# A change to a kernel

A Trainium2 kernel in raw Bass. Each change is traced through the code before it is run; then its result is given, and at the end why.

## The inputs

From the reference program:

~~~python
D_MODEL = 1024
BATCH = 1
SEQ = 256
DEPTH = 1
HEAD_DIM = 64
DIL_GROUPS = ((128, 1), (512, 4), (2048, 16))
N_DIL_GROUPS = 3
A_HEADS_PER_GROUP = 4
A_HEADS = N_DIL_GROUPS * A_HEADS_PER_GROUP
A_WIDTH = A_HEADS * HEAD_DIM
A_OUT = A_HEADS_PER_GROUP * HEAD_DIM
SB_HEADS = 8
SB_WIDTH = SB_HEADS * HEAD_DIM
BLOCK = 128
ROPE_THETA = 10000.0
MEM_LEN = 256
X_HEADS = 4
X_HEAD_DIM = 128
X_WIDTH = X_HEADS * X_HEAD_DIM
D_FF = ((8 * D_MODEL // 3 + 127) // 128) * 128
CONV_WIDTH = 3
EPS = 1e-6
IN_COLS = 3 * A_WIDTH + 3 * SB_WIDTH + 2 * D_MODEL
DEPTH_2 = 2
CHUNK = 64
D_POOL = D_MODEL // 4
POOL_WINDOWS = (2, 4, 8, 16)
N_POOL_GROUPS = len(POOL_WINDOWS)
POOL_GROUP = D_POOL // N_POOL_GROUPS
D_GMLP = 3 * D_MODEL // 8
GMLP_HEADS = 4
GMLP_HEAD_DIM = D_GMLP // GMLP_HEADS
GMLP_BLOCK = 128
D_CONV = D_MODEL - D_POOL - D_GMLP
CONV_WIDTH_2 = 31
D_MIX = D_POOL + D_GMLP + D_CONV
D_IN = D_POOL + 2 * D_GMLP + 2 * D_CONV
D_FF_2 = 2816
N_EXPERTS = 8
TOP_K = 2
def setup_inputs(seed=0):
    out = dict(first_inputs(seed))
    for name, value in second_inputs(seed + 1).items():
        if name != "x":
            out[name + "_2"] = value
    return out
def setup_inputs(seed=0):
    import zlib
    import numpy as np
    out = dict(_drawn_inputs(seed))
    spreads = {}
    factors = {'b_gate': 8.0,
     'ln_x_g': 4.219,
     'ln_mem_g': 7.967,
     'ln_ffn_g': 6.452,
     'conv_b': 8.0,
     'gm_norm_g_2': 3.542,
     'conv_ln_b_2': 3.648,
     'conv_pw_b_2': 2.989}
    for name, (base, spread) in spreads.items():
        noise = np.random.default_rng([zlib.crc32(name.encode()), seed]).standard_normal(out[name].shape)
        drawn = base * np.exp(spread * noise) if base else spread * noise
        out[name] = __import__('jax').numpy.asarray(drawn.astype(out[name].dtype))
    for name, factor in factors.items():
        out[name] = (out[name] * factor).astype(out[name].dtype)
    return out
~~~

## The kernel

This version passes the check below. Parts that the changes do not touch are left out, as marked.

~~~python
from contextlib import ExitStack
import numpy as np
import concourse.bass as bass
from concourse import mybir
F = mybir.dt.float32
FR = mybir.dt.float32r
I32 = mybir.dt.int32
ALU = mybir.AluOpType
ACT = mybir.ActivationFunctionType
AX = mybir.AxisListType.X
CAP = 128
NEG = -1.0e30
# ... lines 13 to 32 left out
def shape_constants(cap):
# ... lines 34 to 48 left out
    for g, dil in enumerate((1, 4, 16)):
        for b, (tb, sb) in enumerate(((0, 0), (1, 0), (1, 1))):
# ... lines 51 to 58 left out
    for k, win in enumerate((2, 4, 8, 16)):
# ... lines 60 to 74 left out
        self.sem, self.n, self.items, self.seen = sem, 0, [], {}
# ... lines 76 to 85 left out
    def op(self, fn, *waits, inc=True):
        self.wait(*waits)
        if inc:
            self.n += 1
            self.items.append(lambda e: fn(e).then_inc(self.sem, 1))
        else:
            self.items.append(fn)
        return (self.sem, self.n)
# ... lines 94 to 113 left out
        self.aps, self.free, self.order, self.at = banks, [[] for _ in banks], list(range(len(banks))), 0
    def use(self, order):
        self.order, self.at = list(order), 0
    def take(self):
        b = self.order[self.at % len(self.order)]
        self.at += 1
        return b
def program(nc, x, mem, consts, w, out, cap):
    ctx = ExitStack()
    with ctx:
        def sem(name):
            return ctx.enter_context(nc.semaphore(name))
        def at(name, shape, off, dt=F):
# ... lines 127 to 148 left out
        sm = at("sm", [128, 256], b0 + 3 * KB)
        ph = b0 + 4 * KB
        ident, ones = cb[:, 0:128], cb[:, 128:256]
        banks = [ctx.enter_context(nc.psum_tensor(f"bank{i}", [128, 512], F)) for i in range(8)]
        ps = Banks(banks)
        pe, act, dve, pool, sp = (Queue(sem(n)) for n in ("s_pe", "s_act", "s_dve", "s_pool", "s_sp"))
# ... lines 155 to 172 left out
        def rows(ap, k0, kc, n0, n):
            return ap[k0 * 128:(k0 + kc) * 128, n0:n0 + n].rearrange("(c p) n -> p c n", p=128)
        def add(key, ap, k0, kc, n0, n):
            plan.append((key, rows(ap, k0, kc, n0, n), kc, n))
        def add_wstat(key, ap, n0, n1):
            for c in range(n0, n1, 256):
                add(key, ap, 0, 8, c, 256)
        def add_tstat(key, ap, n0, n):
            for k in (0, 4):
                add(key, ap, k, 4, n0, n)
# ... lines 183 to 246 left out
        class Weights:
            def __init__(self):
                self.slots = [(r, Count(sem(f"s_raw{i}")), []) for i, r in enumerate(raw)]
                self.more = []
                self.sent = self.split = self.taken = 0
# ... lines 252 to 261 left out
            def grow(self, tensors, fenced):
                for i, r in enumerate(tensors):
# ... lines 264 to 266 left out
            def send(self):
# ... lines 268 to 272 left out
                key, src, kc, cols = plan[n]
# ... lines 274 to 276 left out
                if key == "mc":
# ... lines 278 to 290 left out
            def do_split(self):
                n = self.split
                key, src, kc, cols = plan[n]
# ... lines 294 to 311 left out
                self.split += 1
                self.send()
            def take(self, key, depth=None):
                n = self.taken
                if depth is None:
                    depth = 3 if first_wide - 3 <= n < first_moe else 2
                assert plan[n][0] == key, (plan[n][0], key, n)
                while self.split <= min(n + depth, self.limit - 1):
                    self.do_split()
                self.taken += 1
                kc, cols = plan[n][2], plan[n][3]
                v = [t[:, 0:kc * cols].rearrange("p (c n) -> p c n", n=cols)
                     for t in (splitH[self.buffer(n)], splitL[self.buffer(n)])]
                return v[0], v[1], self.ready[n], n
            def release(self, n, tok):
                self.released[n] = [tok]
            def ahead(self, depth=2):
                while self.split <= min(self.taken + depth, self.limit - 1):
# ... lines 330 to 338 left out
        def chunks_of(product, kcs, by, ready, *waits):
            if by is None or not pe.news([by[b] for _, b in kcs]):
                def f(e):
                    for q, (a, b) in enumerate(kcs):
# ... lines 343 to 345 left out
            for q, (a, b) in enumerate(kcs):
                t = pe.op(lambda e, q=q, a=a, b=b: product(e, q, a, b), ready, by[b], *waits)
            return t
        def wstat(W_, o, nH, nL, m, kcs, start, stop, *waits, by=None):
            H, L, ready, _ = W_
            def product(e, q, a, b):
                return mm3(e, o, H[:, a, m * 128:(m + 1) * 128], L[:, a, m * 128:(m + 1) * 128],
                           nH[:, b, :], nL[:, b, :], start and q == 0, stop and q == len(kcs) - 1)
            return chunks_of(product, kcs, by, ready, *waits)
        def tstat(W_, o, nH, nL, tb, kcs, cols, start, stop, *waits, by=None):
            H, L, ready, _ = W_
            def product(e, q, a, b):
                return mm3(e, o, nH[:, b, tb * 128:(tb + 1) * 128], nL[:, b, tb * 128:(tb + 1) * 128],
                           H[:, a, cols[0]:cols[1]], L[:, a, cols[0]:cols[1]],
                           start and q == 0, stop and q == len(kcs) - 1)
            return chunks_of(product, kcs, by, ready, *waits)
# ... lines 362 to 391 left out
        def square_sums(src, junk, width, c0, c1, d, eps, tb, *waits):
            half = width // 2
            for h, c in enumerate((c0, c1)):
# ... lines 395 to 402 left out
        def stat(q, slot, tb):
            return sm[:, 32 * q + slot + tb:32 * q + slot + tb + 1]
        def rstd_of(src, junk, width, slot, *waits):
# ... lines 406 to 408 left out
            return sm[:, slot:slot + 2], newton(cols, [f() for f in sums])
# ... lines 410 to 429 left out
        def norm_cols(scr, ts, gname, g0, H, L, *waits, ks=range(8)):
            got = []
            for k in ks:
# ... lines 433 to 439 left out
                g = split_from_psum(H[:, k, :], L[:, k, :], banks[b][:, 0:256], t, *waits,
# ... lines 441 to 444 left out
        def norm_T(src, scr, gname, g0, H, L, slot, *waits):
            ts = norm_rows(src, scr, slot, *waits)
            got = norm_cols(scr, ts, gname, g0, H, L, *waits)
# ... lines 448 to 456 left out
        tzero = pool.op(lambda e: e.memset(sm[:, 250:252], 0.0))
# ... lines 458 to 472 left out
        W = Weights()
# ... lines 474 to 516 left out
        all8 = [(k, k) for k in range(8)]
        def evac(dst, src, *waits, eng=act):
            if eng is act:
                return act.op(lambda e: e.activation(dst, src, ACT.Copy), *waits)
            return dve.op(lambda e: e.tensor_copy(dst, src), *waits)
# ... lines 522 to 537 left out
        for unit in range(12):
# ... lines 539 to 541 left out
            t = wstat(Wt, banks[b][:, 0:256], nAH, nAL, unit % 2, all8, True, True, ps.free[b], by=nx)
# ... lines 543 to 559 left out
        def v_proj(key, ncols, dst, nH, nL, ndy):
            bb = [ps.take(), ps.take()]
            for s in range(2):
                Wt = W.take(key)
# ... lines 564 to 571 left out
        def put(dstf, toks):
            def g(tb, src, t):
                toks.append(evac(dstf(tb), src, t))
# ... lines 575 to 579 left out
        Wt = W.take("va2")
        for tb in range(2):
            b = ps.take()
            t = tstat(Wt, banks[b][:, 0:256], nAH, nAL, tb, all8, (0, 256), True, True, ps.free[b])
            va_t.append(evac(vA[:, tb, 512:768], banks[b][:, 0:256], t))
# ... lines 585 to 588 left out
        def fill_b():
            for s in range(4):
                Wt = W.take("qkb")
                for m in range(2):
                    u = 2 * s + m
                    b = ps.take()
                    t = wstat(Wt, banks[b][:, 0:256], nAH, nAL, m, all8, True, True, ps.free[b])
                    dst = (qB if u < 4 else kB)[:, u % 4, :]
                    qkb_t[u] = evac(dst, banks[b][:, 0:256], t)
# ... lines 598 to 601 left out
            for s in range(2):
                Wt = W.take("xk")
                for m in range(2):
                    u = 2 * s + m
                    b = ps.take()
                    t = wstat(Wt, banks[b][:, 0:256], nBH, nBL, m, all8, True, True, nm, ps.free[b])
                    xk_t[u] = evac(kX[:, u, :], banks[b][:, 0:256], t)
# ... lines 609 to 615 left out
        def attn_a():
# ... lines 617 to 619 left out
            for i in range(len(its) + 2):
                if i < len(its):
                    j, tb = its[i]
                    W_ = 128 * (tb + 1)
# ... lines 624 to 654 left out
                    mx, zz, rz = (sm[:, 16 + 4 * (i % 2) + q:17 + 4 * (i % 2) + q] for q in range(3))
# ... lines 656 to 659 left out
                if 1 <= i <= len(its):
# ... lines 661 to 673 left out
                    for y_, b in enumerate(bk):
                        n = min(4, nblk - 4 * y_) * 128
                        ev.append(evac(Pt[:, 512 * y_:512 * y_ + n], banks[b][:, 0:n], t, st.get(("v", q - 2))))
                        ps.free[b] = [ev[-1]]
                    st[("t", q)] = ev
                if i >= 2:
# ... lines 680 to 683 left out
                    def f(e, Pt=Pt, j=j, tb=tb, b=b):
                        blocks = [(g, sb) for g in range(3) for sb in range(tb + 1)]
                        for x_, (g, sb) in enumerate(blocks):
# ... lines 687 to 776 left out
        def fill_gates():
            for s in range(4):
                for q, key in enumerate(("ga", "gb")):
                    Wt = W.take(key)
                    for m in range(2):
                        u = 2 * s + m
                        b = ps.take()
                        t = wstat(Wt, banks[b][:, 0:256], nAH, nAL, m, all8, True, True, ps.free[b])
# ... lines 785 to 799 left out
        Wt = W.take("bra")
        for u in range(8):
            b = bankA[u // 2]
            t = wstat(Wt, banks[b][:, 256 * (u % 2):256 * (u % 2) + 256], yTH, yTL, u, [(0, 0), (1, 1)], True, True,
# ... lines 804 to 807 left out
        for s in range(4):
# ... lines 809 to 811 left out
            for m in range(2):
                t = wstat(Wt, banks[b][:, 256 * m:256 * m + 256], yTH, yTL, 2 * (s % 2) + m,
# ... lines 814 to 819 left out
            for q, (c, tc) in enumerate(((bankA[s], tA[2 * s + 1]), (b, t))):
# ... lines 821 to 834 left out
        def down(Wt, nH, nL, kcs, start, stop, *waits, by=None, acc=(0, 1, 2, 3)):
            got = []
            for i, b in enumerate(acc):
                half = i % 2
                got.append(tstat(Wt, banks[b][:, :], nH, nL, i // 2, kcs, (512 * half, 512 * half + 512),
                                 start, stop, ps.free[b] if start else None, *waits, by=by))
            return got
        def add_down(t, acc=(0, 1, 2, 3)):
            done = ([], [])
            for i, b in enumerate(acc):
# ... lines 845 to 847 left out
                                                                                 ALU.add), t[i]))
                ps.free[b] = [done[i // 2][-1]]
            return done
        class Rows:
            def __init__(self, slot):
                self.slot, self.last = slot, {}
            def added(self, i, t):
                tb, h = i // 2, i % 2
                self.last[i] = act.op(lambda e: e.activation(
                    scr[:, tb, 512 * h:512 * h + 512], X[:, tb, 512 * h:512 * h + 512], ACT.Square,
                    accum_out=stat(3 + h, self.slot, tb)), t)
            def half_sums(self, slot, last, eps):
                t = []
                for tb in range(2):
                    c0, c1, d = (stat(q, slot, tb) for q in (3, 4, 5))
                    t.append(dve.op(lambda e, c0=c0: e.tensor_scalar(c0, c0, -0.5 / 1024, -0.5 * eps, ALU.mult,
                                                                     ALU.add), last[2 * tb]))
                for tb in range(2):
                    c0, c1, d = (stat(q, slot, tb) for q in (3, 4, 5))
                    t[tb] = dve.op(lambda e, c0=c0, c1=c1, d=d: e.scalar_tensor_tensor(
                        d, c1, -0.5 / 1024, c0, ALU.mult, ALU.add), t[tb], last[2 * tb + 1])
                return t
            def finish(self, tpe):
                t = newton([[stat(q, self.slot, tb) for q in (0, 5, 6)] for tb in range(2)],
                           self.half_sums(self.slot, self.last, EPS))
                return sm[:, self.slot:self.slot + 2], t
        class Lazy:
            def __init__(self, gcol, H, L, rows, home, table):
                self.gcol, self.H, self.L, self.rows, self.table = gcol, H, L, rows, table
                self.R = self.D = None
                if home is not None:
                    self.R = at(f"R{len(norm_r)}", [128, 256], home)
                    self.D = at(f"D{len(norm_r)}", [128, 2, 128], home + KB)
                norm_r.append(None)
                self.n = [None] * 8
            def turn(self, k, b):
                def f(e):
                    for tb in range(2):
                        last = e.transpose(banks[b][:, tb * 128:tb * 128 + 128],
                                           X[:, tb, k * 128:(k + 1) * 128], ident)
                    return last
                self.tp = pe.op(f, self.tx[0][k // 4], self.tx[1][k // 4], ps.free[b])
                return self.tp
            def split(self, k, b, t):
                self.n[k] = split_from_psum(self.H[:, k, :], self.L[:, k, :], banks[b][:, 0:256], t,
                                            scale=self.gcol(k))
                ps.free[b] = self.n[k]
            def last_slab(self, Wt, nH, nL, kcs, *waits, by=None, acc=(0, 1, 2, 3), spare=(4, 5, 6, 7)):
                self.tx = ([None, None], [None, None])
                self.acc, self.spare = acc, spare
                def bank(i):
                    h = i % 2
                    return tstat(Wt, banks[acc[i]][:, :], nH, nL, i // 2, kcs, (512 * h, 512 * h + 512),
                                 False, True, *waits, by=by)
                def add(i, t):
                    xs = X[:, i // 2, 512 * (i % 2):512 * (i % 2) + 512]
                    d = dve.op(lambda e: e.tensor_tensor(xs, xs, banks[acc[i]][:, :], ALU.add), t)
                    ps.free[acc[i]] = [d]
                    self.tx[i // 2][i % 2] = d
                    return d
# ... lines 908 to 913 stand in the diff
                W.release(Wt[3], t3)
# ... lines 915 to 934 stand in the diff
                    wstat(Wt, banks[bk[m]][:, 0:256], nH, nL, m, all8[:4], True, False, ps.free[bk[m]], by=self.n)
                self.later()
                tt = [wstat(Wt, banks[bk[m]][:, 0:256], nH, nL, m, all8[4:], False, True, by=self.n)
                      for m in range(2)]
                W.release(Wt[3], tt[1])
                return tt
            def spread(self):
                R, D, td = self.R, self.D, self.td
                b = ps.take()
                def f(e):
                    for tb in range(2):
                        last = e.matmul(banks[b][:, 128 * tb:128 * tb + 128], ones, D[:, tb, :],
                                        start=True, stop=True)
                    return last
                t = pe.op(f, td, ps.free[b])
# ... lines 950 to 957 stand in the diff
                                by=self.n))
                W.release(Wt[3], tt[1])
                return tt
            def scaled(self, dst, src, *waits):
                return dve.op(lambda e: e.tensor_tensor(dst, src, self.R[:, :], ALU.mult), self.tR, *waits)
        def gain(name, g0):
            return lambda k: pcol(name, g0 + k)
        acc_wo = (4, 6, 5, 7)
        lz = Lazy(gain("ln_x_g", 0), nAH, nAL, Rows(0), ph + 50 * KB, ACT.Exp)
        for s in range(4):
            Wt = W.take("wo", 2 if s == 3 else 3)
            kcs = [(0, 2 * s), (1, 2 * s + 1)]
            if s < 3:
                t = down(Wt, mixH, mixL, kcs, s == 0, False, by=n1, acc=acc_wo)
                W.release(Wt[3], t[3])
            else:
                lz.last_slab(Wt, mixH, mixL, kcs, by=n1, acc=acc_wo, spare=(0, 1, 2, 3))
        ps.use([4, 5, 6, 7, 0, 1, 2, 3])
        q_t = {}
        tt = []
        bk = [ps.take() for _ in range(4)]
        tt += lz.first_pair(W.take("xq", 1), bk[0:2])
        tt += lz.second_pair(W.take("xq", 1), bk[2:4])
        for u in range(4):
            q_t[u] = lz.scaled(qB[:, u, :], banks[bk[u]][:, 0:256], tt[u])
            ps.free[bk[u]] = [q_t[u]]
        ps.use(range(8))
        st = {}
        XS = 128.0 ** -0.5
        o_t = []
        mixd = [mixed[2], mixed[3]]
        for i in range(4 + 2):
            if i < 4:
                b = ps.take()
                def f(e, b=b, i=i):
                    for tb in range(2):
                        last = e.matmul(banks[b][:, 256 * tb:256 * tb + 256], qB[:, i, tb * 128:tb * 128 + 128],
                                        kX[:, i, :], start=True, stop=True)
                    return last
                t = pe.op(f, q_t[i], xk_t[i], ps.free[b])
                S = SC[i % 2]
                mx = sm[:, 32 + 8 * (i % 2):34 + 8 * (i % 2)]
                zz = sm[:, 34 + 8 * (i % 2):36 + 8 * (i % 2)]
                t = dve.op(lambda e, b=b, mx=mx: e.tensor_reduce(
                    mx, banks[b][:, :].rearrange("p (t m) -> p t m", t=2), AX, ALU.max), t, mixd,
                    st.get(("t", i - 2)))
                t = dve.op(lambda e, mx=mx: e.tensor_scalar(mx, mx, -XS, None, ALU.mult), t)
                ta = [act.op(lambda e, b=b, S=S, tb=tb, mx=mx, zz=zz: e.activation(
                    S[:, 256 * tb:256 * tb + 256], banks[b][:, 256 * tb:256 * tb + 256], ACT.Exp,
                    bias=mx[:, tb:tb + 1], scale=XS, accum_out=zz[:, tb:tb + 1]), t, mixd,
                    st.get(("t", i - 2))) for tb in range(2)]
                ps.free[b] = list(ta)
                t = dve.op(lambda e, zz=zz: e.reciprocal(zz, zz), ta)
                st[i] = [dve.op(lambda e, S=S, tb=tb, zz=zz: e.tensor_scalar(
                    S[:, 256 * tb:256 * tb + 256], S[:, 256 * tb:256 * tb + 256], zz[:, tb:tb + 1], None,
                    ALU.mult), t) for tb in range(2)]
            if 1 <= i <= 4:
                q = i - 1
                b = ps.take()
                def f(e, b=b, q=q):
# ... lines 1018 to 1024 left out
                st[("e", q)] = evac(PT[q % 2][:, 0:512], banks[b][:, :], t, st.get(("v", q - 2)), mixd)
# ... lines 1026 to 1040 left out
        for s in range(2):
            Wt = W.take("xo", 3 - s)
            kcs = [(0, 2 * s), (1, 2 * s + 1)]
            if s < 1:
                t = down(Wt, yTH, yTL, kcs, True, False, by=o_t)
                W.release(Wt[3], t[3])
            else:
# ... lines 1048 to 1050 left out
                lz.last_slab(Wt, yTH, yTL, kcs, by=o_t)
# ... lines 1052 to 1058 left out
        wsT = at("wsT", [128, 4, 128], ph + 25 * KB)
# ... lines 1060 to 1065 left out
        sq = at("sq", [128, 3, 256], ph + 45 * KB)
        rs = at("rs", [128, 2, 256], ph + 48 * KB)
        sgc = at("sgc", [128, 3, 256], ph + 56 * KB)
        py = at("py", [128, 2, 256], ph + 59 * KB)
        at_rows = at("at_rows", [128, 2, 256], ph + 61 * KB)
        diag = at("diag", [128, 31, 128], base + 112 * KB)
        rt = at("rt", [128, 8, 8], ph + 72 * KB)
        rtH = at("rtH", [128, 8, 8], ph + 72 * KB + 256, FR)
        rtL = at("rtL", [128, 8, 8], ph + 72 * KB + 512, FR)
        c2 = at("c2", [128, 328], ph + 73 * KB)
        def row_load(dst, vec, n, *waits):
            return load(dst, vec.rearrange("(a n) -> a n", a=1).broadcast_to([128, n]), *waits)
        def layer_loads(l, *waits):
            a = [row_load(gmrow[:, :], w["gm_norm_g_2"][l], 384, *waits),
                 load(wsr[:, :, :], w["gm_ws_2"][l].rearrange("h i j -> i h j"), *waits),
                 load(pww[:, :, :], w["conv_pw_w_2"][l].rearrange("(c p) n -> p c n", p=128), *waits)]
            for q in range(2):
                a.append(load(plw[64 * q:64 * q + 64, :, :],
                              w["pool_w_2"][l].rearrange("(c q) i j -> q i c j", q=2)[q], *waits))
            return a
        hz = pool.op(lambda e: e.memset(hc[:, :, 0:32], 0.0), tx)
        got = {}
        def first_loads():
            got["grow"] = row_load(grow[:, :], w["ln_f_g"], 1024, tx)
            got["band"] = cload(band[:, :, :].rearrange("p g t -> p (g t)"), "band", "band")
            got["layer"] = layer_loads(0, tx)
        up = [[at(f"up{q}{m}", [128, 256], ph + (39 + 2 * q + m) * KB) for m in range(2)] for q in range(2)]
        fb = [at(f"fb{i}", [128, 2, 256], ph + 60 * KB + 2 * KB * i) for i in range(6)]
        CW = PCOL["conv_w"]
        def ffn(lz, conv, nxt, loads):
            hfree = {i: None for i in range(4)}
            gfree = {0: None, 1: None}
            hT = {}
            t = None
            nn = []
            ps.use([0, 2, 1, 3, 4])
            for i in range(12):
                if i == 1:
                    down_banks()
                if i == 3:
                    loads()
                if i < 11:
                    G, V, Y = fb[i % 2], fb[2 + i % 2], fb[4 + i % 2]
                    ev = {}
                    early = []
                    if i == 0:
                        bk = [ps.take() for _ in range(4)]
                        early.append((bk[0:2], lz.first_pair(W.take("ug", 1), bk[0:2])))
                        Wt = W.take("uv", 1)
                        if conv:
                            ps.use([4, 5, 6, 7])
                            ts = unit_rows(X, scr, lz.r, lz.tr)
                            def left():
                                nn.extend(norm_cols(scr, ts, "ln_ffn_g", 0, nAH, nAL, ks=range(4))[0])
                                W.ahead(1)
                            early.append((bk[2:4], lz.second_pair(Wt, bk[2:4], left)))
                            nn.extend(norm_cols(scr, ts, "ln_ffn_g", 0, nAH, nAL, ks=range(4, 8))[0])
                        else:
                            early.append((bk[2:4], lz.second_pair(Wt, bk[2:4])))
                            nn.extend(lz.n)
                    for which, key in enumerate(("ug", "uv")):
# ... lines 1127 to 1133 stand in the diff
                            W.release(Wt[3], tt[1])
                        if not conv:
                            ev[which] = []
                            for m in range(2):
                                src = up[which][m][:, :]
                                tq = lz.scaled(src, banks[bk[m]][:, 0:256], tt[m], ev[0] if which else gfree[i % 2])
                                ps.free[bk[m]] = [tq]
                                if which == 0:
                                    tq = act.op(lambda e, G=G, m=m, src=src: e.activation(G[:, m, :], src, ACT.Silu),
                                                tq, gfree[i % 2])
                                else:
                                    tq = dve.op(lambda e, G=G, Y=Y, m=m, src=src: e.tensor_tensor(Y[:, m, :], G[:, m, :], src, ALU.mult),
                                                tq, ev[0], gfree[i % 2])
                                ev[which].append(tq)
                            continue
                        D = (G, V)[which]
                        last = []
                        for m in range(2):
                            ch = 22 * which + 2 * i + m
                            src, tq = banks[bk[m]][:, 0:256], tt[m]
                            if i == 0:
                                src = up[which][m][:, :]
                                tq = lz.scaled(src, banks[bk[m]][:, 0:256], tt[m])
                                ps.free[bk[m]] = [tq]
                            wc = [prm[:, CW + 44 * k + ch:CW + 44 * k + ch + 1] for k in range(3)]
                            ta = act.op(lambda e, D=D, m=m, src=src, wc=wc, ch=ch: e.activation(
                                D[:, m, :], src, ACT.Identity, bias=pcol("conv_b", ch), scale=wc[2]),
                                tq, gfree[i % 2])
                            tb_ = dve.op(lambda e, D=D, m=m, src=src, wc=wc: e.scalar_tensor_tensor(
                                D[:, m, 1:256], src[:, 0:255], wc[1], D[:, m, 1:256], ALU.mult, ALU.add), ta)
                            last.append(dve.op(lambda e, D=D, m=m, src=src, wc=wc: e.scalar_tensor_tensor(
                                D[:, m, 2:256], src[:, 0:254], wc[0], D[:, m, 2:256], ALU.mult, ALU.add), tb_))
                            if i > 0:
                                ps.free[bk[m]] = [last[-1]]
                        if which == 0:
                            ev[0] = act.op(lambda e, G=G: e.activation(G[:, :, :], G[:, :, :], ACT.Silu), last)
                        else:
                            ev[1] = dve.op(lambda e, G=G, V=V, Y=Y: e.tensor_tensor(
                                Y[:, :, :], G[:, :, :], V[:, :, :], ALU.mult), last, ev[0], gfree[i % 2])
                    h = RBH[:, 512 * (i % 4):512 * (i % 4) + 512]
                    l = RBL[:, 512 * (i % 4):512 * (i % 4) + 512]
                    yf = Y[:, :, :].rearrange("p m t -> p (m t)")
                    ta = act.op(lambda e, h=h, yf=yf: e.activation(h, yf, ACT.Copy), ev[1], hfree[i % 4])
                    tl = dve.op(lambda e, h=h, l=l, yf=yf: e.tensor_tensor(l, yf, h.bitcast(F), ALU.subtract), ta)
                    gfree[i % 2] = [ta, tl]
                    hT[i] = ([ta, tl], h.rearrange("p (m t) -> p m t", m=2), l.rearrange("p (m t) -> p m t", m=2))
                if i > 0:
                    q = i - 1
                    rdy, h, l = hT[q]
                    Wt = W.take("ud", 2 if q == 10 else 3)
                    if q == 10:
                        nxt.last_slab(Wt, h, l, [(0, 0), (1, 1)], rdy)
                    else:
                        t = down(Wt, h, l, [(0, 0), (1, 1)], q == 0, False, rdy)
                        W.release(Wt[3], t[3])
                        hfree[q % 4] = [t[3]]
            return nxt.tx
        gg = sm[:, 240:248]
        xg = at("xg", [128, 2, 1024], ph + 60 * KB)
        junk2 = at("junk2", [128, 2, 1024], ph + 12 * KB)
        class BothRows(Rows):
# ... lines 1195 to 1202 left out
            def added(self, i, t):
                Rows.added(self, i, t)
                self.tx[i] = t
                if i == 3:
                    self.gained(0)
                    self.gained(2)
            def finish(self, tpe):
# ... lines 1210 to 1218 left out
                return sm[:, 2:4], newton([[stat(q, 2, tb) for q in (0, 5, 6)] for tb in range(2)], t)
# ... lines 1220 to 1224 left out
        both = BothRows(0)
        both.tx, both.tg, both.last2 = {}, {}, {}
# ... lines 1227 to 1229 left out
        nxt = Lazy(lambda k: gg[:, k:k + 1], nAH, nAL, both, ph + 70 * KB, ACT.Sigmoid)
        tx = ffn(lz, True, nxt, first_loads)
        lz, ll, lcn = nxt, got["layer"], got["band"]
        def mixers(l, lz, ll, tx, nxt):
            ndy = lz.n
            ps.use([0, 2, 1, 3, 4])
            dwc = PCOL["conv_dw_w_2"] + 93 * l
            for k in range(31):
                tdiag = pool.op(lambda e, k=k: e.tensor_scalar(
                    diag[:, k, :], ident, prm[:, dwc + 3 * k:dwc + 3 * k + 1], None, ALU.mult), tx)
            th = {}
            tc = {}
            def tap(u, k):
                return hc[:, u, 2 + k:258 + k], prm[:, dwc + u + 3 * k:dwc + u + 3 * k + 1]
            def taps():
                t = {}
                for k in range(31):
                    for u in (1, 2):
                        o = co[:, u, :]
                        v, wk = tap(u, k)
                        if k == 0:
                            t[u] = dve.op(lambda e, o=o, v=v, wk=wk, u=u: e.tensor_scalar(
                                o, v, wk, pcol("conv_dw_b_2", 3 * l + u), ALU.mult, ALU.add), th[u])
                        else:
                            t[u] = dve.op(lambda e, o=o, v=v, wk=wk: e.scalar_tensor_tensor(
                                o, v, wk, o, ALU.mult, ALU.add), t[u])
                        tc[u] = t[u]
                        yield
            dve_taps = taps()
            def some_taps(n):
                for _ in range(n):
                    next(dve_taps, None)
            def glu(u, bk, tt):
                t = lz.scaled(sgc[:, u, :], banks[bk[1]][:, 0:256], tt[1])
                ps.free[bk[1]] = [t]
                t = act.op(lambda e: e.activation(sgc[:, u, :], sgc[:, u, :], ACT.Sigmoid), t)
                t = lz.scaled(sgc[:, u, :], sgc[:, u, :], t)
                th[u] = dve.op(lambda e: e.tensor_tensor(hc[:, u, 32:288], banks[bk[0]][:, 0:256], sgc[:, u, :],
                                                         ALU.mult), tt[0], t, hz)
                ps.free[bk[0]] = [th[u]]
            bk = [ps.take() for _ in range(4)]
            tt = lz.first_pair(W.take("mc", 1), bk[0:2])
            tt += lz.second_pair(W.take("mc", 1), bk[2:4])
            ps.use([4, 5, 6, 7, 0, 2, 1, 3])
            glu(1, bk[0:2], tt[0:2])
            glu(2, bk[2:4], tt[2:4])
            some_taps(6)
            Wt = W.take("mc")
            bk = [ps.take(), ps.take()]
            tt = [wstat(Wt, banks[bk[m]][:, 0:256], nAH, nAL, m, all8, True, True, ps.free[bk[m]], by=ndy)
                  for m in range(2)]
            W.release(Wt[3], tt[1])
            some_taps(6)
            glu(0, bk, tt)
            act.op(lambda e: e.activation(sm[:, 250:251], sm[:, 251:252], ACT.Silu), tzero)
            if l == 0:
                lz.rows.residual()
            b = ps.take()
            def f(e, b=b):
                for h in range(4):
                    last = e.transpose(banks[b][:, h * 128:(h + 1) * 128], wsr[:, h, :], ident)
# ... lines 1291 to 1300 stand in the diff
                                       t, lz.tr[tb]))
                    return toks[-1]
                return g
            tv = []
            for _ in v_proj("mv", 384, put_r(lambda tb: vn[:, tb, :], tv), nAH, nAL, ndy):
                some_taps(5)
            r, tr = rstd_of(vn, yg, 384, 4, tv)
            tvn = [dve.op(lambda e, tb=tb: e.scalar_tensor_tensor(vn[:, tb, :], vn[:, tb, :], r[:, tb:tb + 1],
                                                                  gmrow[:, :], ALU.mult, ALU.mult), tr, ll)
                   for tb in range(2)]
            tu = []
            for _ in v_proj("mu", 384, put_r(lambda tb: uu[:, tb, :], tu), nAH, nAL, ndy):
                some_taps(5)
            ps.use(range(4, 8))
            Wt = W.take("ma")
            ta = []
            row = put_r(lambda tb: at_rows[:, tb, :], ta)
            for tb in range(2):
                b = ps.take()
                t = tstat(Wt, banks[b][:, 0:256], nAH, nAL, tb, all8, (0, 256), True, True, ps.free[b])
                ps.free[b] = [row(tb, banks[b][:, 0:256], t)]
            W.release(Wt[3], t)
            some_taps(6)
            catH, catL = nBH, nBL
            cat = {}
            pooled = []
            for m in range(2):
                b = ps.take()
                def f(e, b=b, m=m):
                    for q in range(2):
                        o, g = banks[b][64 * q:64 * q + 64, :], 2 * m + q
                        e.matmul(o[:, 0:256], at_rows[:, 0, 64 * g:64 * g + 64], band[:, g, 0:256],
                                 start=True, stop=False)
                        last = e.matmul(o[:, 128:256], at_rows[:, 1, 64 * g:64 * g + 64], band[:, g, 256:384],
                                        start=False, stop=True)
                    return last
                tband = pe.op(f, ta, lcn, ps.free[b])
                pooled.append(evac(py[:, m, :], banks[b][:, 0:256], tband))
                ps.free[b] = [pooled[m]]
            tz = []
            for tb in range(2):
                b = ps.take()
                def f(e, b=b, tb=tb):
                    for h in range(4):
                        last = e.matmul(banks[b][:, 96 * h:96 * h + 96], wsT[:, h, :],
                                        vn[:, tb, 96 * h:96 * h + 96], start=True, stop=True)
                    return last
                t = pe.op(f, tw, tvn, ps.free[b])
                for h in range(4):
                    t2 = dve.op(lambda e, b=b, tb=tb, h=h: e.scalar_tensor_tensor(
                        yg[:, tb, 96 * h:96 * h + 96], banks[b][:, 96 * h:96 * h + 96],
                        pcol("gm_b_2", 4 * l + h), uu[:, tb, 96 * h:96 * h + 96], ALU.add, ALU.mult), t, tu, tr)
                ps.free[b] = [t2]
                tz.append(t2)
            W.ahead(3)
            b = ps.take()
            def f(e, b=b):
                for k in range(31):
                    last = e.matmul(banks[b][:, 0:256], diag[:, k, :], hc[:, 0, 2 + k:258 + k],
# ... lines 1360 to 1366 stand in the diff
            for m in range(2):
                b = ps.take()
                def f(e, b=b, m=m):
                    for q in range(2):
                        last = e.matmul(banks[b][64 * q:64 * q + 64, 0:256], plw[64 * q:64 * q + 64, m, :],
                                        py[64 * q:64 * q + 64, m, :], start=True, stop=True)
                    return last
                t = pe.op(f, pooled[m], ll, ps.free[b])
                cat[m] = split_from_psum(catH[:, m, :], catL[:, m, :], banks[b][:, 0:256], t, tcv,
                                         scale=pcol("pool_scale_2", 2 * l + m))
                ps.free[b] = cat[m]
            for u in range(3):
                b = ps.take()
                def f(e, b=b, u=u):
                    for tb in range(2):
                        last = e.transpose(banks[b][:, 128 * tb:128 * tb + 128],
                                           yg[:, tb, 128 * u:128 * u + 128], ident)
                    return last
                t = pe.op(f, tz, ps.free[b])
                cat[2 + u] = split_from_psum(catH[:, 2 + u, :], catL[:, 2 + u, :], banks[b][:, 0:256], t, tcv)
                ps.free[b] = cat[2 + u]
            some_taps(100)
            INV = 1.0 / 384
            def colsum(src, *waits):
                b = ps.take()
                def f(e):
                    for u in range(3):
                        last = e.matmul(banks[b][:, 0:256], ones, src[:, u, :], start=(u == 0), stop=(u == 2))
                    return last
                return b, pe.op(f, ps.free[b], *waits)
            Wt = W.take("mo", 0)
            down(Wt, catH, catL, [(0, 0), (1, 1)], True, False, by=cat)
            W.release(Wt[3], pe.now())
            Wt = W.take("mo", 0)
            down(Wt, catH, catL, [(0, 2)], False, False, by=cat)
            b, t = colsum(co, list(tc.values()))
            down(Wt, catH, catL, [(1, 3)], False, False, by=cat)
            W.release(Wt[3], pe.now())
            td = []
            for u in range(3):
                t1 = dve.op(lambda e, u=u, b=b: e.scalar_tensor_tensor(
                    dd[:, u, :], banks[b][:, 0:256], -INV, co[:, u, :], ALU.mult, ALU.add), t)
                td.append(act.op(lambda e, u=u: e.activation(sq[:, u, :], dd[:, u, :], ACT.Square), t1))
            ps.free[b] = [t1]
            b = ps.take()
            def f(e, b=b):
                for tb in range(2):
                    for u in range(3):
                        last = e.matmul(banks[b][:, 2 * tb:2 * tb + 2], sq[:, u, 128 * tb:128 * tb + 128],
                                        ones[:, 0:2], start=(u == 0), stop=(u == 2))
                return last
            t = pe.op(f, td, ps.free[b])
            Wt = W.take("mo", 0)
            down(Wt, catH, catL, [(0, 4)], False, False, by=cat)
            t = [dve.op(lambda e, b=b, tb=tb: e.tensor_scalar(
                stat(5, 8, tb), banks[b][:, 2 * tb:2 * tb + 1], -0.5 * INV, -0.5 * EPS, ALU.mult, ALU.add), t)
                for tb in range(2)]
            ps.free[b] = t
            t = newton([[stat(q, 8, tb) for q in (0, 5, 6)] for tb in range(2)], list(t))
            t = [dve.op(lambda e, tb=tb: e.tensor_scalar(rs[:, tb, 0:128], ident, stat(0, 8, tb), None, ALU.mult),
                        t[tb]) for tb in range(2)]
# ... lines 1428 to 1463 left out
            down(Wt, catH, catL, [(1, 5)], False, False, by=cat)
            W.release(Wt[3], pe.now())
            Wt = W.take("mo", 2)
            nxt.last_slab(Wt, catH, catL, [(0, 6), (1, 7)], by=cat)
# ... lines 1468 to 1502 left out
        iota, before, tie, eidx = c2[:, 0:128], c2[:, 128:256], c2[:, 256:320], c2[:, 320:328]
# ... lines 1504 to 1518 left out
        ps.free[b] = [t]
# ... lines 1520 to 1530 left out
        L = rr[:, 0:16].rearrange("p (t e) -> p t e", t=2)
# ... lines 1532 to 1542 left out
        ps.free[b] = t
        lj = L.unsqueeze(2).broadcast_to([128, 2, 8, 8])
        le = L.unsqueeze(3).broadcast_to([128, 2, 8, 8])
# ... lines 1546 to 1561 left out
        t = dve.op(lambda e: e.tensor_reduce(m1, L, AX, ALU.max, negate=True), t)
        trl = dve.op(lambda e: e.tensor_tensor(RAL[:, :], scf, RAH[:, :].bitcast(F), ALU.subtract), trow, trh)
        tx1 = [act.op(lambda e, tb=tb: e.activation(gate[:, tb, :], L[:, tb, :], ACT.Exp,
# ... lines 1565 to 1574 left out
        ps.free[b] = [t]
# ... lines 1576 to 1586 left out
        misc.free = ps.free
        misc.use([2, 3])
        def experts(jobs, posof, gateof, ready0):
# ... lines 1590 to 1597 left out
            def gather(j):
# ... lines 1599 to 1610 left out
                for n, (src, dst) in enumerate(((tokH, xgH[j % 2]), (tokL, xgL[j % 2]))):
# ... lines 1612 to 1632 left out
            def scatter(j, blocks=(0, 1)):
                for tb in blocks:
                    for half in range(2):
# ... lines 1636 to 1646 left out
                        st[("added", j, tb)] = st.get(("added", j, tb), []) if half else []
                        st[("added", j, tb)].append(d)
# ... lines 1649 to 1664 left out
            for c in range(len(chunks) + 1):
                if c < len(chunks):
                    j, i = chunks[c]
                    bk = {}
                    for which, key in enumerate(("moe_wg_2", "moe_wu_2")):
                        b = ps.take()
                        for s in range(2):
                            H, Lw, rdy, n = W.take(key)
                            def f(e, b=b, s=s, H=H, Lw=Lw, j=j):
                                for k in range(4):
                                    kk = 4 * s + k
                                    last = mm3(e, banks[b][:, :], xgH[j % 2][:, kk, :], xgL[j % 2][:, kk, :],
                                               H[:, k, :], Lw[:, k, :], s == 0 and k == 0, s == 1 and k == 3)
# ... lines 1678 to 1699 left out
                if c > 0:
# ... lines 1701 to 1707 left out
                    for s in range(2):
                        H, Lw, rdy, n = W.take("moe_wd_2")
                        def f(e, s=s, H=H, Lw=Lw, q=q, i=i):
                            for k in range(2):
                                kk = 2 * s + k
                                for half in range(2):
                                    last = mm3(e, banks[half][:, :], hTH[q % 2][:, 128 * kk:128 * kk + 128],
                                               hTL[q % 2][:, 128 * kk:128 * kk + 128],
                                               H[:, k, 512 * half:512 * half + 512],
# ... lines 1717 to 1732 left out
            return tuple(st[("added", jobs - 1, tb)] for tb in range(2))
# ... lines 1734 to 1741 left out
        W.limit = len(plan)
# ... lines 1743 to 1792 left out
        for q, (items, seen, n0) in zip(queues, saved):
# ... lines 1794 to 1846 left out
~~~

## The check

Each version is built for the chip and then run in the instruction-level simulator with its race detector on. The run must end, and the outputs must be finite and agree with the reference within bounds. A version can fail by a data race, a semaphore race, a deadlock, NaN or inf, wrong values, a read of memory that it has not written, or a refusal by the build. The simulator fills memory that was never written with NaN and refuses most reads of bytes that still belong to an earlier tile.

## Change 1, to the kernel above

~~~diff
--- before.py
+++ after.py
@@ -908,6 +908,7 @@
                 d0 = add(0, bank(0))
                 self.rows.added(0, d0)
                 d2 = add(2, bank(2))
+                self.rows.added(2, d2)
                 d1 = add(1, bank(1))
                 t = [self.turn(k, spare[k]) for k in range(4)]
                 t3 = bank(3)
@@ -915,20 +916,19 @@
                 for k in range(4):
                     self.split(k, spare[k], t[k])
                 d3 = add(3, t3)
-                self.rows.added(2, d2)
                 self.rows.added(1, d1)
                 self.rows.added(3, d3)
-                act.op(lambda e: e.activation(sm[:, 250:251], sm[:, 251:252], self.table), tzero)
             def later(self):
                 t = [self.turn(4 + k, b) for k, b in enumerate(self.spare)]
+                for k, b in enumerate(self.spare):
+                    self.split(4 + k, b, t[k])
+                act.op(lambda e: e.activation(sm[:, 250:251], sm[:, 251:252], self.table), tzero)
                 self.r, self.tr = self.rows.finish(self.tp)
                 norm_r.append((self.r, self.tr))
                 D, r = self.D, self.r
                 if self.R is not None:
                     self.td = [dve.op(lambda e, tb=tb: e.tensor_scalar(D[:, tb, :], ident, r[:, tb:tb + 1], None,
                                                                        ALU.mult), self.tr[tb]) for tb in range(2)]
-                for k, b in enumerate(self.spare):
-                    self.split(4 + k, b, t[k])
             def first_pair(self, Wt, bk):
                 nH, nL = self.H, self.L
                 for m in range(2):
@@ -950,8 +950,8 @@
                 self.tR = act.op(lambda e: e.activation(R[:, :], banks[b][:, 0:256], ACT.Copy), t)
                 ps.free[b] = [self.tR]
             def second_pair(self, Wt, bk, between=None):
+                tt = [wstat(Wt, banks[bk[0]][:, 0:256], self.H, self.L, 0, all8, True, True, ps.free[bk[0]], by=self.n)]
                 self.spread()
-                tt = [wstat(Wt, banks[bk[0]][:, 0:256], self.H, self.L, 0, all8, True, True, ps.free[bk[0]], by=self.n)]
                 if between:
                     between()
                 tt.append(wstat(Wt, banks[bk[1]][:, 0:256], self.H, self.L, 1, all8, True, True, ps.free[bk[1]],
@@ -1127,7 +1127,7 @@
                         if i == 0:
                             bk, tt = early[which]
                         else:
-                            Wt = W.take(key)
+                            Wt = W.take(key, 3 if i < 10 else 2)
                             bk = [ps.take(), ps.take()]
                             tt = [wstat(Wt, banks[bk[m]][:, 0:256], nAH, nAL, m, all8, True, True,
                                         ps.free[bk[m]], by=nn) for m in range(2)]
@@ -1291,10 +1291,10 @@
                 return last
             t = pe.op(f, ll, ps.free[b])
             bv = banks[b][:, :].rearrange("p (h i) -> p h i", h=4)
-            tw = [dve.op(lambda e, bv=bv: e.tensor_copy(wsT[0:64, :, :], bv[0:64, :, :]), t),
-                  dve.op(lambda e, bv=bv: e.tensor_copy(wsT[64:128, :, 64:128], bv[64:128, :, 64:128]), t),
-                  dve.op(lambda e: e.memset(wsT[64:128, :, 0:64], 0.0), t)]
-            ps.free[b] = [tw[1]]
+            tw = [evac(wsT[0:64, :, :], bv[0:64, :, :], t),
+                  evac(wsT[64:128, :, 64:128], bv[64:128, :, 64:128], t),
+                  pool.op(lambda e: e.memset(wsT[64:128, :, 0:64], 0.0), t, tdiag)]
+            ps.free[b] = tw[0:2]
             def put_r(dstf, toks):
                 def g(tb, src, t):
                     toks.append(act.op(lambda e: e.activation(dstf(tb), src, ACT.Copy, scale=lz.r[:, tb:tb + 1]),
@@ -1360,7 +1360,7 @@
                                     start=(k == 0), stop=(k == 30))
                 return last
             tcv = pe.op(f, tdiag, th[0], ps.free[b])
-            some_taps(18)
+            some_taps(9)
             tc[0] = act.op(lambda e, b=b: e.activation(co[:, 0, :], banks[b][:, 0:256], ACT.Identity,
                                                        bias=pcol("conv_dw_b_2", 3 * l)), tcv)
             ps.free[b] = [tc[0]]
~~~

### Trace

1. Hunks in order.
 - `last_slab`: `self.rows.added(2, d2)` moves up, before `add(1, bank(1))`. It writes `scr[:, 1, 0:512]` and `stat(3, slot, 1)`. The dummy table activation leaves this function.
 - `later`: splits 4..7 (spare banks, `H`/`L` chunks 4..7) and the dummy on `sm[:, 250:251]` now precede `rows.finish` and the `D` writes.
 - `second_pair`: the `wstat` into `bk[0]` precedes `spread()`.
 - `ffn`: ug/uv take depth is 3 for i in 1..9 and 2 for i = 10.
 - `mixers`: the `wsT` copies go to ScalarE and the memset to GpSimd; `ps.free[b]` holds two ScalarE tokens.
 - `some_taps(18)` becomes `some_taps(9)`.

2. `added(2, d2)`: i=2 gives tb=1, h=0. It reads `X[:, 1, 0:512]`, whose last writer is d2, and it waits on d2. `added(0)` uses half 0 of tb 0, so scr bytes and stat columns are disjoint. Could scr overlap operands of products still running? In the old order it followed `self.split(3, ...)`, which waits for turn 3 but not for `bank(3)`, so the new exposure is only against `bank(1)` and the turns, which read X and `ident`. The address of scr is left out. `BothRows.added` calls `gained(0)` and `gained(2)` only at i == 3, still after all four `added`, so `tx[2]` is set.

3. `later`: for spare (0,1,2,3), turn 4 goes to bank 0, waiting on `ps.free[0]` from split 0. Split 4 waits on its own `t[0]`, then sets `n[4]` and `ps.free[0]`. Can VectorE now block ahead of `newton`? The splits wait on PE turns, which wait on `tx[..][1]`, the d1 and d3 adds queued earlier. ScalarE has already queued `added(3)`. Every token comes from an item created earlier in program order, so no cycle forms. `self.tp` is still the last turn when `finish` reads it. The dummy waits on `tzero` and touches only columns 250 and 251, away from the stats.

4. `second_pair`: `wstat` takes no bank, so `spread` still gets bank 0 (xq) or bank 4 (ffn). Its wait `ps.free[b]` is the token list of split 4, set in `later` during `first_pair`. The product needs `self.n`, all eight of which are filled by then, and `ps.free[bk[0]]`. `D` is guarded by `td`; R's first readers wait `self.tR`. The `between` call still runs after `spread`, so `norm_cols` sees the same bank rotation.

5. Depth: the ring size is left out, but `W.take("ud", 3)` and `W.take("wo", ... 3)` already split n+3 with only items through n-1 released. At i=1, the ug take at n splits through n+3; n-1 is uv of i=0, released inside `second_pair`. Next uv: its n-1 is ug, released after `tt[1]`. Middle trip i=5: ug's n-1 is ud of q=3, released after `down`. At i=9, uv reaches ud8, ug10, uv10. At i=10, ug reaches uv10 and ud9, and uv reaches ud9 and ud10. The following ud9 keeps its depth 3 and reaches both first mc items as before, so the special `mc` send is not brought forward by these takes.

6. `wsT`: is each operand legal? ScalarE reads PSUM fp32 and writes SBUF; GpSimd touches only SBUF partitions 64..127. The two copies and the memset cover disjoint rectangles that fill the tile. The old reader in the preceding layer is the `tz` matmul on PE; all three wait on t, a later PE token, and the Trainium skill's TensorE page states that matmuls complete in program order. The consumer is `pe.op(f, tw, tvn, ...)`, receiving all three tokens.

7. Could the memset's pool increment arrive while a diag increment is outstanding, making the count ambiguous? The Trainium skill's GPSIMD page warns that consecutive Pool instructions do not form a barrier across cores. The added `tdiag` wait makes diag k=30 finish first. Both bank readers are now on ScalarE, and both tokens free the bank.

8. Taps: 31 × 2 = 62 steps. Nine fewer are issued before the bias activation; `some_taps(100)` drains the rest before `colsum(co, list(tc.values()))`, so `tc[1]` and `tc[2]` are final. The moved taps write `co[:, 1:3]` and read `hc`, while the ScalarE op writes `co[:, 0]`. Can cat splits overwrite `hc`? They wait on `tcv`, which ends the `diag` and hc[0] reads. The addresses of hc and nB are left out; nothing printed shows an overlap with the u = 1, 2 columns.

9. The riskiest new access is the GpSimd memset of `wsT`, closed by `t, tdiag` and by `tw` in the consumer's waits. What remains are hidden addresses and the hidden ring size. No printed line leads to a fault, so the forecast is a pass.

Verdict before the run: it passes the check (chance of passing: 87 in 100).

### Result

The version passed the check.

## Why change 1 passed

A near version failed with a data race:

~~~text
RaceCondition: Serialization hazard (Pool instruction with Q7 core 4 writing SBUF partitions 64-79 then Pool instruction with Q7 core 0 writing SBUF partitions 64-79): the earlier instruction is Pool instruction #39 and engine Pool is only synchronized with Pool instructions through #6 when the current instruction issues; two Q7 cores both reading, or both writing, the same 16 SBUF partitions at the same time can corrupt data and hang the Pool engine (seen on trn2 hardware). Make the Pool engine wait for the earlier instruction's completion before it issues the current one.
Earlier instruction:
[cut]
~~~

From that version to this one:

~~~diff
--- before.py
+++ after.py
@@ -1294,5 +1294,5 @@
             tw = [evac(wsT[0:64, :, :], bv[0:64, :, :], t),
                   evac(wsT[64:128, :, 64:128], bv[64:128, :, 64:128], t),
-                  pool.op(lambda e: e.memset(wsT[64:128, :, 0:64], 0.0), t)]
+                  pool.op(lambda e: e.memset(wsT[64:128, :, 0:64], 0.0), t, tdiag)]
             ps.free[b] = tw[0:2]
             def put_r(dstf, toks):
~~~

The riskiest spot is the memset that moves from VectorE to GpSimd: `pool.op(lambda e: e.memset(wsT[64:128, :, 0:64], 0.0), t, tdiag)`. In a Pool instruction the Q7 cores are counted from the operand's start partition, a rule shown by the message. The operand starts at partition 64, so core 0 writes 64-79. The 31 `diag[:, k, :]` builds start at partition 0, so there core 4 writes 64-79.

The skill's GPSIMD page states that consecutive Pool instructions are no barrier between cores. The PE token `t` does not cover the builds, whose reader, the `diag` matmul, is issued later. `tdiag` is the token of the k=30 build, so with it every build is complete before the memset issues.

The near version lacks only `tdiag`. Its message gives core 4 then core 0, both writing partitions 64-79, with Pool synchronized only through #6 while the earlier instruction is #39. That #39 is one of the `diag` builds is likely; the message does not name it. The tiles need not overlap: the hazard is two cores both reading, or both writing, the same 16 partitions, real on trn2.

In the kernel before the change this memset ran on VectorE, so the pair did not exist.

The trace in hindsight. The decision lay in steps 7 and 9, which name the memset and `tdiag` as the closing wait. Step 7 quotes the right non-barrier rule but asks about an ambiguous semaphore count; it never compares the start partitions, 64 against 0, that put core 0 and core 4 on partitions 64-79. The recount agrees: 62 taps, nine fewer early ones, turns 4 to 7 on the spare banks, and uv at i=9 reaching ud8, ug10, uv10. Steps 2, 5 and 8 rested on left-out addresses or ring size; the pass settles those doubts for the simulator, not for a chip.

To carry over. When an operation on a partition slice moves to GpSimd, compare its start partition with those of earlier Pool instructions still in flight; where the starts differ and the partitions overlap, look for a wait on the earlier one's completion, even if the tiles are different.
